# A change to a kernel

A Trainium2 kernel in raw Bass. Each change is traced through the code before it is run; then its result is given, and at the end why.

## The inputs

From the reference program:

~~~python
D_MODEL = 1024
BATCH = 1
SEQ = 512
DEPTH = 1
N_MIXERS = 2
N_ATTN_LAYERS = (DEPTH + N_MIXERS - 1) // N_MIXERS
N_FOURIER_LAYERS = DEPTH // N_MIXERS
N_DIFF_HEADS = 8
DIFF_HEAD_DIM = D_MODEL // N_DIFF_HEADS // 2
DIFF_V_DIM = 2 * DIFF_HEAD_DIM
Q_BLOCK = 128
N_FOURIER_GROUPS = 4
FOURIER_GROUP_DIM = D_MODEL // N_FOURIER_GROUPS
N_EXPERT_GROUPS = 4
EXPERTS_PER_GROUP = 4
N_EXPERTS = N_EXPERT_GROUPS * EXPERTS_PER_GROUP
EXPERT_TOP_K = 2
D_EXPERT = D_MODEL // 2
N_ADA = 6
ADA_INIT_SCALE = 0.5
EPS = 1e-6
DEPTH_2 = 2
N_ATTN_HEADS = 8
HEAD_DIM = D_MODEL // 16
ATTN_DIM = N_ATTN_HEADS * HEAD_DIM
FORGET_BIAS_MEAN = 3.0
POOL_WINDOWS = (2, 4, 8, 16)
N_POOL_GROUPS = len(POOL_WINDOWS)
POOL_GROUP_DIM = D_MODEL // 8
POOL_DIM = N_POOL_GROUPS * POOL_GROUP_DIM
EVEN_IN_DIM = 3 * ATTN_DIM + N_ATTN_HEADS + POOL_DIM
EVEN_MIX_DIM = ATTN_DIM + POOL_DIM
CONV_DIM = D_MODEL
CONV_WIDTH = 31
D_FF = 2816
FFN_CONV_WIDTH = 3
N_EVEN = (DEPTH_2 + 1) // 2
def setup_inputs(seed=0):
    out = dict(first_inputs(seed))
    for name, value in second_inputs(seed + 1).items():
        if name != "x":
            out[name + "_2"] = value
    return out
def setup_inputs(seed=0):
    import zlib
    import numpy as np
    out = dict(_drawn_inputs(seed))
    spreads = {}
    factors = {'norm_mix': 5.969,
     'norm_ffn': 4.306,
     'attn_lam_q1': 200.0,
     'attn_lam_k1': 53.16,
     'attn_lam_q2': 8.0,
     'attn_lam_k2': 8.0,
     'attn_subln': 6.316,
     'router_group_b': 8.0,
     'router_expert_b': 8.0,
     'even_q_norm_g_2': 6.118,
     'even_k_norm_g_2': 4.964,
     'odd_dw_b_2': 3.254,
     'odd_ln_b_2': 6.627,
     'ffn_conv_b_2': 3.172}
    for name, (base, spread) in spreads.items():
        noise = np.random.default_rng([zlib.crc32(name.encode()), seed]).standard_normal(out[name].shape)
        drawn = base * np.exp(spread * noise) if base else spread * noise
        out[name] = __import__('jax').numpy.asarray(drawn.astype(out[name].dtype))
    for name, factor in factors.items():
        out[name] = (out[name] * factor).astype(out[name].dtype)
    return out
~~~

## The kernel

This version passes the check below. Parts that the changes do not touch are left out, as marked.

~~~python
from contextlib import ExitStack
import concourse.bass as bass
from concourse import mybir
F32 = mybir.dt.float32
F32R = mybir.dt.float32r
I32 = mybir.dt.int32
U32 = mybir.dt.uint32
ALU = mybir.AluOpType
ACT = mybir.ActivationFunctionType
AX = mybir.AxisListType
P = 128
T = 512
NT = T // P
D = 1024
KC = D // P
H = 8
DH = 64
NE = 16
NG = 4
# ... lines 20 to 22 left out
FC = FF // P
WIN = (2, 4, 8, 16)
TAPS = 31
SLOTS = 4
AHEAD = 2
RING = 12
# ... lines 29 to 36 left out
POOL_TAPS = 9
# ... lines 38 to 40 left out
class Cols:
    def __init__(self, widths):
        self.at, self.n = {}, 0
        for name, w in widths:
            self.at[name] = (self.n, w)
            self.n += w
# ... lines 47 to 55 stand in the diff
              ("ln_g", KC), ("ln_b", KC), ("dw_w", KC * TAPS), ("ffn_norm", 2 * KC),
              ("ffn_w", 2 * FC * 2 * 3), ("ffn_b", 2 * FC * 2)])
class Stream:
    def __init__(self, sem, name, src, raw, hi, lo, loaded=None, before=0):
        self.src, self.raw, self.hi, self.lo = src, raw, hi, lo
        self.loaded = [sem(f"{name}_loaded{s}") for s in range(SLOTS)] if loaded is None else loaded
        self.before = before
        self.hi_done = sem(f"{name}_hi_done")
        self.lo_done = sem(f"{name}_lo_done")
        self.used = sem(f"{name}_used")
    def load(self, sp, i, c, src_i=None):
        s = c % SLOTS
        j = i if src_i is None else src_i
        src = self.src[j:j + 1, s] if isinstance(j, int) else self.src[bass.ds(j, 1), s]
        sp.wait_ge(self.lo_done, i * SLOTS + (c + 1))
        sp.dma_start(self.raw[:, s, :], src).then_inc(self.loaded[s], 16)
    def split_hi(self, act, i, c):
        s = c % SLOTS
        act.wait_ge(self.loaded[s], i * 16 + (self.before + 16 * (c // SLOTS + 1)))
        act.wait_ge(self.used, i * SLOTS + (c + 1))
        act.activation(self.hi[:, s, :], self.raw[:, s, :], ACT.Copy).then_inc(self.hi_done, 1)
    def split_lo(self, dve, i, c):
        s = c % SLOTS
        dve.wait_ge(self.hi_done, i * SLOTS + (c + 1))
        dve.tensor_tensor(self.lo[:, s, :], self.raw[:, s, :], self.hi[:, s, :].bitcast(F32),
                          ALU.subtract).then_inc(self.lo_done, 1)
    def ready(self, pe, i, c):
        pe.wait_ge(self.lo_done, i * SLOTS + (SLOTS + c + 1))
    def multiplied(self, eng, i, c):
        eng.wait_ge(self.used, i * SLOTS + (SLOTS + c + 1))
    def parts(self, c, k, n=P):
        s = c % SLOTS
        return self.hi[:, s, k * n:(k + 1) * n], self.lo[:, s, k * n:(k + 1) * n]
class ExpertStream:
    def __init__(self, sem, src, ring, hi, lo, loaded):
        self.src, self.ring, self.hi, self.lo = src, ring, hi, lo
# ... lines 92 to 95 left out
    def load(self, sp, base, i, c):
        sp.wait_ge(self.lo_done, base + (c + 1))
        sp.dma_start(self.ring[:, c], self.src[bass.ds(i, 1), c]).then_inc(self.loaded[c][0], 16)
    def split_hi(self, act, base, lap, c):
        loaded, before = self.loaded[c % RING]
        act.wait_ge(loaded, lap * 16 + (before + 16 * (c // RING + 1)))
        act.wait_ge(self.used, base + (c + 1))
        act.activation(self.hi[c % PARTS_M], self.ring[:, c % RING], ACT.Copy).then_inc(self.hi_done, 1)
# ... lines 104 to 113 left out
def build(nc, a, out):
    ctx = ExitStack()
    with ctx:
        def sb(name, shape, dt=F32, stack=ctx):
            return stack.enter_context(nc.sbuf_tensor(name, shape, dt))
        def sem(name):
            return ctx.enter_context(nc.semaphore(name))
        const = sb("const", [P, CONST.n])
        param = sb("param", [P, PARAM.n])
        x = sb("x", [P, KC, T])
        with ExitStack() as st:
            h_hi = sb("h_hi", [P, KC, T], F32R, stack=st)
            h_lo = sb("h_lo", [P, KC, T], F32R, stack=st)
            raw = sb("raw", [P, SLOTS, 1024], stack=st)
        ring = sb("ring", [P, RING, 1024])
        w_hi = sb("w_hi", [P, SLOTS, 1024], F32R)
        w_lo = sb("w_lo", [P, SLOTS, 1024], F32R)
        tmp = sb("tmp", [P, 4, T])
        ones = sb("ones", [P, P])
# ... lines 133 to 142 stand in the diff
        w_r = sb("w_r", [P, KC, NG + NE])
        rounds = sb("rounds", [P, 1], I32)
# ... lines 145 to 151 left out
        at_nm = sb("at_nm", [P, 2, 2])
        at_sum = sb("at_sum", [P, 2, 2])
# ... lines 154 to 159 left out
        o_ssq = sb("o_ssq", [P, NT, H])
        o_std = sb("o_std", [P, NT, H])
# ... lines 162 to 169 stand in the diff
            v = sb("v", [P, NT, D], stack=st)
            hd_qk = sb("hd_qk", [P, 2, 2, T], stack=st)
            at_pt = sb("at_pt", [P, 2, NT, P], stack=st)
            o = sb("o", [P, NT, D], stack=st)
            hd_bias = sb("hd_bias", [P, 2, 2 * T - P], stack=st)
# ... lines 175 to 209 left out
        with ExitStack() as st:
# ... lines 211 to 236 left out
            e_x = [e_x0, sb("e_x1", [P, D], stack=st)]
            e_y = [e_y0, sb("e_y1", [P, D], stack=st)]
        h_dram = nc.dram_tensor("h_dram", (T, D), F32, kind="Internal").ap()
        y_dram = nc.dram_tensor("y_dram", (2 * T, D), F32, kind="Internal").ap()
# ... lines 241 to 251 stand in the diff
        def PR(name, i=0, w=None):
            s = PARAM[name]
            return param[:, s] if w is None else param[:, s.start + i:s.start + i + w]
        def PR_at(name, i, per=1, off=0):
            s = PARAM[name]
            at = i * per + (s.start + off)
            return param[:, at:at + 1] if isinstance(i, int) else param[:, bass.ds(at, 1)]
# ... lines 259 to 269 stand in the diff
                          [(loaded, 16 * A_GROUPS) for loaded in sa.loaded] + [(in_x, 16), (in_const, 16),
# ... lines 271 to 278 stand in the diff
        acc_free, v_mm, v_out = sems("acc_free v_mm v_out")
        lam_step, lam_mm, lam_e = sems("lam_step lam_mm lam_e")
        hd_ready, s_ready, s_free, nm_ready, exp_ready = sems("hd_ready s_ready s_free nm_ready exp_ready")
        r_ready, c_ready, a_ready = sems("r_ready c_ready a_ready")
        tr_ready, pt_ready, o_ready, o_copied, o_squared = sems("tr_ready pt_ready o_ready o_copied o_squared")
        o_std_done, o_r_done, o_scaled, o_last, o_tr = sems("o_std_done o_r_done o_scaled o_last o_tr")
        h32_done, h_turned, h_tok_done, h_stored, router_mm = sems("h32_done h_turned h_tok_done h_stored router_mm")
        route, route_sel, route_exp, rounds_done = sems("route route_sel route_exp rounds_done")
        onehot_done, slots_done, slot_idx, iota_done, idx_ready = sems("onehot_done slots_done slot_idx iota_done idx_ready")
        e_turned, e_hi_done, e_lo_done = sems("e_turned e_hi_done e_lo_done")
        silu_done, hid_done, hid_turned, hid_hi_done, hid_lo_done = sems(
            "silu_done hid_done hid_turned hid_hi_done hid_lo_done")
        y_evicted, scattered, y_free, y_added, y_turned = sems("y_evicted scattered y_free y_added y_turned")
        y_loaded = in_ada
        out_sem = sem("out_sem")
        w2_in, q2_done, q2_sq, q2_rrep, q2_rb, k2_done = sems(
            "w2_in q2_done q2_sq q2_rrep q2_rb k2_done")
        v2_done, zeroed, u2_done = sems("v2_done zeroed u2_done")
        q2_ssq, q2_std, q2_r = lam_mm, o_std_done, o_r_done
        wf_hi_done, wf_done, f_mm, f_copied = lam_e, o_last, v_mm, cond_done
        f_step, f_exp = sems("f_step f_exp")
        c_rows_done, glu_zero = ones_done, rb_copied
        win_step, win_done, mix_step, mixed_done, pool_mm = sems("win_step win_done mix_step mixed_done pool_mm")
        g_hd, g_ck, g_nck, g_s, g_free, g_nm, g_exp, g_r, g_p = sems(
            "g_hd g_ck g_nck g_s g_free g_nm g_exp g_r g_p")
        g_tr, g_pt, g_o, g_hi, g_lo = sems("g_tr g_pt g_o g_hi g_lo")
        tap0, tap1, conv_done, silu2, gv_done, ghi_done, glo_done, down_done = sems(
            "tap0 tap1 conv_done silu2 gv_done ghi_done glo_done down_done")
        diag_done, pe_taps, merged = sems("diag_done pe_taps merged")
        sig_done, glu_done, dve_tap, prod_done, part_step, part_done, centred, ln_silu = sems(
            "sig_done glu_done dve_tap prod_done part_step part_done centred ln_silu")
# ... lines 310 to 337 stand in the diff
                with sp.Fori(0, NE) as i:
                    for c in range(RING):
                        sm.load(sp, r * (12 * NE) + i * 12, i, c)
            sp.wait_ge(y_free, n_rounds * NE + 2)
            for t in range(NT):
                for choice in range(2):
                    row = choice * T + t * P
                    sp.dma_start(y_tok[:, choice, t], y_dram[row:row + P]).then_inc(y_loaded[t], 16)
            for c in range(SLOTS):
                sb_.load(sp, 0, c)
            sp.wait_ge(y_turned, KC)
            sp.dma_start(w_pool[:], a["w_pool"]).then_inc(w2_in, 16)
            sp.dma_start(w_f[:], a["w_f"]).then_inc(w2_in, 16)
# ... lines 351 to 353 left out
            for n, m in enumerate(LAST_FIRST):
                sp.wait_ge(x_new, 6 * KC + n + 1)
                sp.dma_start(out[:, m], x[:, m]).then_inc(out_sem, 16)
            sp.wait_ge(out_sem, 16 * KC)
        @block.scalar
        def _(act):
            norm = [0]
            def rms_square(n, j, k, ready=None, src=x, sem=x_new):
                if j == 0:
                    sqrt_table()
                if ready is not None:
                    act.wait_ge(sem, ready + j + 1)
                act.wait_ge(sq_free, KC * n + j + 1)
                act.activation(tmp[:, j % 4], src[:, k], ACT.Square).then_inc(sq_done, 1)
            def two_squares(ready):
                for j, k in enumerate(LAST_FIRST):
                    if j == 0:
                        sqrt_table()
                    act.wait_ge(x_new, ready + j + 1)
                    for half in range(2):
                        act.wait_ge(sq_free, KC * 2 + 2 * j + half + 1)
# ... lines 375 to 381 stand in the diff
            def split_and_square(stream, i, c0, blocks, n, ready, done=0):
# ... lines 383 to 387 left out
            def rms_std(n):
                act.wait_ge(sq_free, 4 + KC * (n + 1))
                act.activation(std, ps[:, SSQ, 0:P], ACT.Sqrt, bias=C("eps"), scale=1.0 / D).then_inc(std_done, 1)
            def hi_parts(at, bias=None):
                for k in range(KC):
                    act.wait_ge(t_done, at + k + 1)
                    if bias is None:
                        ins = act.activation(h_hi[:, k], tmp[:, k % 4], ACT.Copy)
                    else:
# ... lines 397 to 403 stand in the diff
                    act.wait_ge(in_x1, 16)
# ... lines 405 to 435 stand in the diff
                    act.wait_ge(v_mm, b + 1)
                else:
                    sa.multiplied(act, 0, KC - 1)
                act.activation(v[:, t, n * T:(n + 1) * T], ps[:, b], ACT.Copy).then_inc(v_out, 1)
            sa.split_hi(act, 0, KC + 3)
            def evict_qk(c, bank):
                h, key = (c - KC) // 2, c % 2
# ... lines 443 to 454 stand in the diff
                    act.wait_ge(o_ready, g - 1)
                act.activation(at_pt[:, g % 2], ps[:, 4].rearrange("p (k c) -> p k c", k=NT), ACT.Copy)\
                   .then_inc(pt_ready, 1)
            def squares_of_o(g):
                h, t = g // NT, g % NT
                act.wait_ge(o_copied, g + 1)
                if g >= 2:
                    act.wait_ge(o_squared, g - 1)
                act.activation(junk[:, g % 2], o[:, t, h * P:(h + 1) * P], ACT.Square,
                               accum_out=o_ssq[:, t, h:h + 1]).then_inc(o_squared, 1)
            def root_of_o(h0, h1):
                act.wait_ge(o_squared, NT * h1)
                act.activation(o_std[:, :, h0:h1], o_ssq[:, :, h0:h1], ACT.Sqrt, bias=C("eps"), scale=1.0 / P)\
                   .then_inc(o_std_done, 1)
            def o_hi(h):
                act.wait_ge(o_tr, h + 1)
                act.activation(h_hi[:, h], ps[:, o_bank(h)], ACT.Copy, scale=subln[:, 0:1]).then_inc(hhi_done, 1)
            act.wait_ge(lam_mm, 1)
            act.activation(lam_exp[:], ps[:, RB, LAM_AT:LAM_AT + 2], ACT.Exp).then_inc(lam_e, 1)
# ... lines 474 to 510 stand in the diff
                act.wait_ge(h_turned, t + 1)
                act.activation(h_tok[:, t].rearrange("p (b c) -> p b c", b=2), ps[:, t % 2 * 2:t % 2 * 2 + 2], ACT.Copy)\
# ... lines 513 to 516 left out
            act.activation(r44[:, 1], r44[:, 0], ACT.Exp).then_inc(route_exp, 1)
            act.wait_ge(route_sel, 2)
            act.activation(r4[:, 9], r4[:, 8], ACT.Exp).then_inc(route_exp, 1)
# ... lines 520 to 523 left out
            def expert_tokens_hi(n):
                act.wait_ge(e_turned, n + 3)
                act.activation(e_hi[:].rearrange("p (b k) c -> p b (k c)", b=2), ps[:, 0:2], ACT.Copy).then_inc(e_hi_done, 1)
            def gate_silu(base, c, n):
                sm.multiplied(act, base, c)
                act.wait_ge(hid_done, n + 1)
                act.activation(e_silu[:], ps[:, 2], ACT.Silu).then_inc(silu_done, 1)
            def hidden_hi(n):
                act.wait_ge(hid_turned, n + 2)
                act.activation(hid_hi[:].rearrange("p f c -> p (f c)"), ps[:, 4], ACT.Copy).then_inc(hid_hi_done, 1)
            def evict_y(base, c, n, s):
                sm.multiplied(act, base, c)
                act.wait_ge(y_free, n + 1)
                act.activation(e_y[s][:].rearrange("p (b c) -> p b c", b=2), ps[:, 5:7], ACT.Copy).then_inc(y_evicted, 1)
# ... lines 538 to 593 left out
            act.activation(qk_std[:].rearrange("p k t j -> p (k t j)"), ps[:, SSQ, 0:KC * NT * 2], ACT.Sqrt,
                           bias=C("eps")).then_inc(q2_std, 1)
# ... lines 596 to 612 left out
            def g_exps(i, t):
# ... lines 614 to 616 left out
                act.activation(tmp[:, t % 4, 0:n], tmp[:, t % 4, 0:n], ACT.Exp, bias=at_nm[:, t % 2, 0:1],
                               accum_out=at_sum[:, t % 2, 0:1]).then_inc(g_exp, 1)
# ... lines 619 to 654 left out
            def ffn_act(f, n, t_at, i0, c0):
# ... lines 656 to 658 left out
                def up(it, first):
                    for c in range(SLOTS):
# ... lines 661 to 665 left out
                        act.activation(tmp[:, c], ps[:, c], ACT.Identity,
                                       scale=PR_at("ffn_w", it, 6, 3 * p + (f * 2 + val) * 3 * FC + 2),
                                       bias=PR_at("ffn_b", it, 2, p + (f * 2 + val) * FC)).then_inc(tap0, 1)
# ... lines 669 to 689 left out
            def conv_act(it, first):
                for c in range(SLOTS):
                    if c or not first:
                        sb_.split_hi(act, it + 22, 2 + c + AHEAD)
                    if c % 2:
# ... lines 695 to 699 left out
                        for j in range(PE_TAPS):
                            act.activation(diag[:, p, j], C("ident"), ACT.Copy,
                                           scale=PR_at("dw_w", it, 2 * TAPS, p * TAPS + POOL_TAPS + j))\
                               .then_inc(diag_done, 1)
                        act.wait_ge(glu_done, it * 2 + (2 + p + 1))
                        act.activation(part[:, p], glu[:, p, 0:T], ACT.Copy,
                                       scale=PR_at("dw_w", it, 2 * TAPS, p * TAPS)).then_inc(prod_done, 1)
                        for j in range(1, POOL_TAPS):
                            n = p * (POOL_TAPS - 1) + j - 1
                            act.wait_ge(part_step, it * (2 * POOL_TAPS - 2) + (n + 1))
                            act.activation(prod[:, n % 4], glu[:, p, j:j + T], ACT.Copy,
                                           scale=PR_at("dw_w", it, 2 * TAPS, p * TAPS + j)).then_inc(prod_done, 1)
# ... lines 712 to 725 left out
        def _(pe):
# ... lines 727 to 788 left out
            def qk_part(c, bank, half):
# ... lines 790 to 795 left out
                if half:
                    last.then_inc(sa.used, 1)
            def scores(g):
# ... lines 799 to 801 left out
                if g >= 2:
                    pe.wait_ge(s_free, g - 1)
# ... lines 804 to 808 left out
            def turn(g):
# ... lines 810 to 812 left out
                for k in range(NT):
                    last = pe.transpose(ps[:, 4, k * P:(k + 1) * P], at_p[:, g % 2 * 2, k * P:(k + 1) * P],
                                        C("ident"))
                last.then_inc(tr_ready, 1)
            def values(g):
                h = g // NT
                pe.wait_ge(pt_ready, g + 1)
                if g >= 2:
                    pe.wait_ge(o_copied, g - 1)
# ... lines 822 to 824 left out
                last.then_inc(o_ready, 1)
# ... lines 826 to 837 stand in the diff
            pe.wait_ge(v_out, 1)
            for half in range(2):
                qk_part(KC, 0, half)
            pe.wait_ge(v_out, NT + 3)
            pe.wait_ge(lam_step, 2)
            pe.matmul(ps[:, RB, LAM_AT:LAM_AT + 2], ones[0:DH, :], lam_prod[0:DH, :], start=True, stop=True,
                      skip_group_check=True).then_inc(lam_mm, 1)
            for half in range(2):
                qk_part(KC + 1, 1, half)
            pe.wait_ge(v_out, 2 * NT)
            qk_part(KC + 2, SSQ, 0)
            scores(0)
            scores(1)
            qk_part(KC + 2, SSQ, 1)
            turn(0)
# ... lines 853 to 869 stand in the diff
            two_products(6, 0, 4, lambda k: KC, sa, last_heads)
            for m in range(2, KC):
                sa.ready(pe, 6, m)
                pe.wait_ge(x_new, m - 1)
                for k in range(KC):
                    last = product(ps[:, 4 + m % 2], sa.parts(m, k), k, k == 0, k == KC - 1)
                last.then_inc(sa.used, 1)
                rms_sum(1, m - 2)
            rms_sums(1, first=KC - 2)
            pe.wait_ge(in_param, 48)
# ... lines 880 to 997 left out
            for j in range(KC):
                for half in range(2):
                    pe.wait_ge(sq_done, 2 * KC + 2 * j + half + 1)
# ... lines 1001 to 1019 left out
            for m in range(KC):
                pe.wait_ge(q2_sq, m + 1)
                for t in range(NT):
                    at = (m * NT + t) * 2
                    last = pe.matmul(ps[:, SSQ, at:at + 2], qk_sq[:, m, t * P:(t + 1) * P], C("half"), start=True,
                                     stop=True, skip_group_check=True)
            last.then_inc(q2_ssq, 1)
            pe.wait_ge(wf_done, 1 + 1)
            pe.wait_ge(v2_done, NT)
            for k in range(KC):
                last = product(ps[0:H, 4], (wf_hi[:, k], wf_lo[:, k]), k, k == 0, k == KC - 1)
            last.then_inc(f_mm, 1)
            def turn_logits():
                pe.wait_ge(f_copied, 1 + 1)
                for t in range(NT):
                    last = pe.transpose(ps[:, RB, t * H:(t + 1) * H], fr[0:H, t * P:(t + 1) * P],
                                        const[0:H, CONST["ident"].start:CONST["ident"].start + H])
                last.then_inc(f_mm, 1)
            def running_sum():
# ... lines 1039 to 1045 left out
                last.then_inc(f_mm, 1)
            def turn_sum():
# ... lines 1048 to 1050 left out
                last.then_inc(f_mm, 1)
# ... lines 1052 to 1221 left out
        def _(dve):
            def rms_spread(n, mean=False):
                if mean:
                    dve.wait_ge(sq_free, 4 + KC * (n + 1))
                    dve.tensor_scalar(rstd, ps[:, SSQ, 0:P], 1.0 / D, None, ALU.mult).then_inc(rstd_done, 1)
# ... lines 1227 to 1247 left out
            dve.memset(ones[:], 1.0).then_inc(ones_done, 1)
            dve.sem_inc(sa.lo_done, SLOTS)
            dve.wait_ge(in_param, 32)
            for n in range(2):
# ... lines 1252 to 1270 stand in the diff
                    dve.wait_ge(rb_done, 1)
# ... lines 1272 to 1290 stand in the diff
            dve.tensor_scalar(neg_lam[:, 1:2], neg_lam[:, 0:1], LAM_INIT, None, ALU.subtract).then_inc(lam_step, 1)
            dve.wait_ge(lam_step, 5)
            sa.split_lo(dve, 0, KC + 4)
            def biased(g):
                h, q = g // NT, g % NT
                dve.wait_ge(hd_ready, h + 1)
# ... lines 1297 to 1305 left out
                last.then_inc(s_free, 1)
                dve.wait_ge(s_free, g + 1)
                dve.tensor_scalar(at_nm[:, g % 2], at_m[:, g % 2], -1.0, None, ALU.mult).then_inc(nm_ready, 1)
            def combined(g):
                s = g % 2
                dve.wait_ge(exp_ready, 2 * (g + 1))
                if g >= 2:
                    dve.wait_ge(o_copied, g - 1)
                dve.reciprocal(at_r[:, s], at_sum[:, s]).then_inc(r_ready, 1)
                dve.wait_ge(r_ready, g + 1)
                dve.tensor_scalar(at_c[:, s], at_r[:, s, 1:2], at_sum[:, s, 0:1], neg_lam[:, 1:2], ALU.mult, ALU.mult)\
                   .then_inc(c_ready, 1)
                dve.wait_ge(c_ready, g + 1)
                dve.scalar_tensor_tensor(out=at_p[:, 2 * s], in0=at_p[:, 2 * s + 1], scalar=at_c[:, s, 0:1],
                                         in1=at_p[:, 2 * s], op0=ALU.mult, op1=ALU.add).then_inc(a_ready, 1)
            def copy_o(g):
                h, t = g // NT, g % NT
                dve.wait_ge(o_ready, g + 1)
                dve.tensor_scalar(o[:, t, h * P:(h + 1) * P], ps[:, 5 + g % 2, 0:P], at_r[:, g % 2, 0:1], None, ALU.mult)\
                   .then_inc(o_copied, 1)
# ... lines 1326 to 1331 stand in the diff
                                         in1=h_hi[:, h].bitcast(F32), op0=ALU.mult, op1=ALU.subtract)\
                   .then_inc(hlo_done, 1)
            biased(0)
            biased(1)
            combined(0)
# ... lines 1337 to 1380 stand in the diff
            dve.sem_inc(sm.lo_done, RING)
            rms_spread(1)
            dve.wait_ge(rb_done, 2)
            def norm_chunk(k):
                dve.scalar_tensor_tensor(out=tmp[:, k % 4], in0=x[:, k], scalar=scale2[:, k:k + 1], in1=ps[:, RB],
# ... lines 1386 to 1649 left out
                dve.tensor_tensor(fix16[:, g % 2], w[:, 16:32], C("invcount", 16 * g, 16), ALU.mult).then_inc(mix_step, 1)
# ... lines 1651 to 1724 left out
            def taps_dve(it, p):
                q = it * 2 + p
                own, fresh = ps[:, 4 + p:5 + p], ps[:, RB:RB + 1]
                for n in range(DVE_TAPS):
                    j = POOL_TAPS + PE_TAPS + n
                    src = glu[:, p:p + 1, j:j + T]
# ... lines 1731 to 1773 left out
            for k in range(KC + 2):
                if k < KC:
                    if k >= 4:
                        dve.wait_ge(ln_silu, k - 3)
                    dve.scalar_tensor_tensor(out=tmp[:, k % 4], in0=conv[:, k], scalar=PR("ln_g", k, 1), in1=ps[:, RB],
# ... lines 1779 to 1785 left out
        @block.gpsimd
# ... lines 1787 to 1824 stand in the diff
            pool.wait_ge(rounds_done, 1)
# ... lines 1826 to 1829 left out
            def column(ap, e):
                return ap[:, e:e + 1] if isinstance(e, int) else ap[:, bass.ds(e, 1)]
            def gather(r, e, s, copied):
                pool.wait_ge(e_turned, r * NE + e + 1)
                settle(0)
                pool.tensor_copy(src_e[:, s:s + 1], column(slot_src, e)).then_inc(idx_ready, 1)
# ... lines 1836 to 1839 left out
            def scatter(r, e, s, copied):
                pool.tensor_copy(dst_e[:, s:s + 1], column(slot_dst, e)).then_inc(idx_ready, 1)
# ... lines 1842 to 1874 left out
            def g_stage(i, j, wait=True):
# ... lines 1876 to 1878 left out
                one = (lambda ap, n: ap[:, n]) if isinstance(i, int) else (lambda ap, n: ap[:, bass.ds(n, 1)])
# ... lines 1880 to 1887 left out
            for g in range(NG):
                pool.wait_ge(u2_done, g + 1)
                src, w = u2[:, g], 1
                for d in range(g + 1):
# ... lines 1892 to 1899 left out
                    src, w = dst, 2 * w
# ... lines 1901 to 1965 left out
def kernel(**inputs):
# ... lines 1967 to 1989 left out
    ada = g["ada_w"][0].T.reshape(6, KC, P, D)
# ... lines 1991 to 2015 left out
~~~

## The check

Each version is built for the chip and then run in the instruction-level simulator with its race detector on. The run must end, and the outputs must be finite and agree with the reference within bounds. A version can fail by a data race, a semaphore race, a deadlock, NaN or inf, wrong values, a read of memory that it has not written, or a refusal by the build. The simulator fills memory that was never written with NaN and refuses most reads of bytes that still belong to an earlier tile.

## Change 1, to the kernel above

~~~diff
--- before.py
+++ after.py
@@ -47,9 +47,9 @@
     def __getitem__(self, name):
         a, w = self.at[name]
         return slice(a, a + w)
-CONST = Cols([("ident", P), ("before", P), ("upto", P), ("dist", 2 * T - P), ("causal", P),
+CONST = Cols([("eps", 1), ("one", 1), ("pick", NT * P), ("ident", P), ("before", P), ("upto", P), ("dist", 2 * T - P), ("causal", P),
               ("iota", P), ("slope", H), ("pri", NG), ("tok", NT),
-              ("invcount", NG * 16), ("eps", 1), ("half", 2), ("one", 1), ("pick", NT * P)])
+              ("invcount", NG * 16), ("half", 2)])
 PARAM = Cols([("ada_b", 6 * KC), ("norm_mix", KC), ("norm_ffn", KC), ("norm_final", KC),
               ("subln", 1), ("lam", 4), ("router_b", NG + NE), ("even_norm", KC), ("b_f", H),
               ("q_norm", 1), ("k_norm", 1), ("pool_scale", NG), ("odd_norm", KC), ("dw_b", KC),
@@ -133,10 +133,8 @@
         mod = sb("mod", [P, 6 * KC])
         scale1 = sb("scale1", [P, KC])
         scale2 = sb("scale2", [P, KC])
-        shift_sum = sb("shift_sum", [P, KC])
-        late_sum = sb("late_sum", [P, 2 * KC])
         gain_e = sb("gain_e", [P, KC])
-        scrap = sb("scrap", [P, 1])
+        scrap = sb("scrap", [P, 2])
         at_p = tmp
         junk = sb("junk", [P, 2, P])
         std, rstd = junk[:, 0], junk[:, 1]
@@ -162,8 +160,7 @@
         o_r = sb("o_r", [P, NT, H])
         with ExitStack() as st:
             cond = sb("cond", [P, D], stack=st)
-            ada_pool = sb("ada_pool", [P, 2, D], stack=st)
-            ada_dve = sb("ada_dve", [P, 2, D], stack=st)
+            ada_late = sb("ada_late", [P, SLOTS, D], stack=st)
             rb_kept = sb("rb_kept", [P, T], stack=st)
             with ExitStack() as st2:
                 ada = sb("ada", [P, KC, 2, D], stack=st2)
@@ -241,11 +238,13 @@
         ps = ctx.enter_context(nc.psum_tensor("ps", [P, 8, T], F32))
         SSQ, RB = 7, 6
         def o_bank(h):
-            return SSQ if h < H - 2 else h - (H - 2)
+            return SSQ if h < 5 else h - 5
         LAM_AT = T - 2
         STEPS = NT * H
         CARRY = STEPS - 6
         V_MM = 2 * NT - 1
+        EARLY = CONST["pick"].stop
+        LATE_STEPS = 20
         def C(name, i=0, w=None):
             s = CONST[name]
             return const[:, s] if w is None else const[:, s.start + i:s.start + i + w]
@@ -259,11 +258,10 @@
         sa = Stream(sem, "a", a["w_a"], raw, w_hi, w_lo)
         def sems(names):
             return [sem(n) for n in names.split()]
-        in_const, in_x, in_x1, in_param = sems("in_const in_x in_x1 in_param")
+        in_const, in_x, in_x1, in_param, in_c = sems("in_const in_x in_x1 in_param in_c")
         in_ada = [sem(f"in_ada{f}") for f in range(KC)]
-        in_late_pool = [sem(f"in_late_pool{s}") for s in range(2)]
-        in_late_dve = [sem(f"in_late_dve{s}") for s in range(2)]
-        sb_ = Stream(sem, "b", a["w_b"], raw, w_hi, w_lo, in_late_pool + in_late_dve, 16 * KC)
+        in_late = [sem(f"in_late{s}") for s in range(SLOTS)]
+        sb_ = Stream(sem, "b", a["w_b"], raw, w_hi, w_lo, in_late, 16 * KC)
         fetched = [sem(f"fetched{s}") for s in range(2)]
         sm = ExpertStream(sem, a["w_m"], ring, [w_hi[:, s] for s in range(SLOTS)] + [m_hi[:, s] for s in range(PARTS_M - SLOTS)],
                           [w_lo[:, s] for s in range(SLOTS)] + [m_lo[:, s] for s in range(PARTS_M - SLOTS)],
@@ -271,8 +269,7 @@
                            (in_x1, 16), (in_param, 48)] + [(landed, 16) for landed in in_ada[SLOTS:]])
         ones_done, cond_done = sems("ones_done cond_done")
         ada_step, mod_done, rb_copied = sems("ada_step mod_done rb_copied")
-        shift_mul, shift_row, shift_done = sems("shift_mul shift_row shift_done")
-        late_mul, late_row, late_dve = sems("late_mul late_row late_dve")
+        late_done = sem("late_done")
         x_new, sq_done, sq_free = sems("x_new sq_done sq_free")
         std_done, rstd_done, rms_step, rb_done = sems("std_done rstd_done rms_step rb_done")
         t_done, hhi_done, hlo_done = sems("t_done hhi_done hlo_done")
@@ -310,28 +307,33 @@
         block = ctx.enter_context(nc.Block())
         @block.sync
         def _(sp):
+            sp.dma_start(cond[:], a["c"]).then_inc(in_c, 16)
             sp.dma_start(x[:, 0:KC // 2], a["x"][0]).then_inc(in_x, 16)
             sp.dma_start(x[:, KC // 2:KC], a["x"][1]).then_inc(in_x1, 16)
             sp.dma_start(param[:], a["param"]).then_inc(in_param, 16)
-            sp.dma_start(cond[:], a["c"]).then_inc(in_param, 16)
-            sp.dma_start(const[:], a["const"]).then_inc(in_const, 16)
+            sp.dma_start(const[:, 0:EARLY], a["const"][:, 0:EARLY]).then_inc(in_param, 16)
             for f in range(KC):
                 sp.dma_start(ada[:, f], a["ada_a"][f]).then_inc(in_ada[f], 16)
                 if f < SLOTS:
                     sa.load(sp, 0, f)
+                if f == SLOTS - 1:
+                    sp.dma_start(const[:, EARLY:], a["const"][:, EARLY:]).then_inc(in_const, 16)
+            def load_late(n):
+                if n >= SLOTS:
+                    sp.wait_ge(late_done, n - (SLOTS - 1))
+                sp.dma_start(ada_late[:, n % SLOTS], a["ada_b4"][n]).then_inc(in_late[n % SLOTS], 16)
+            n = 0
+            late = [0] * KC + [0, 0, 0, 0, 1, 2, 2, 1] + [1] * 10 + [0] * 5
+            late[SLOTS + 3] = SLOTS
             for c in range(SLOTS, 4 * KC):
-                sa.load(sp, c // SLOTS, c % SLOTS)
-                j = c - SLOTS
-                if j == 0:
+                sa.load(sp, 0, c)
+                if c == SLOTS:
                     sp.dma_start(w_r[:], a["w_r"]).then_inc(in_param, 16)
-                if j < 2 * KC:
-                    s = j % 2
-                    if j >= 2:
-                        sp.wait_ge(late_row, j - 1)
-                    sp.dma_start(ada_pool[:, s], a["ada_b4"][2 * j]).then_inc(in_late_pool[s], 16)
-                    if j >= 2:
-                        sp.wait_ge(late_dve, j - 1)
-                    sp.dma_start(ada_dve[:, s], a["ada_b4"][2 * j + 1]).then_inc(in_late_dve[s], 16)
+                for _ in range(0 if c >= len(late) else late[c]):
+                    load_late(n)
+                    n += 1
+            for n in range(n, 4 * KC):
+                load_late(n)
             sp.wait_ge(rounds_done, 1)
             n_rounds = sp.value_load(rounds[0:1, 0:1], min_val=1, max_val=NT)
             with sp.Fori(0, n_rounds) as r:
@@ -375,7 +377,7 @@
                         act.activation(tmp[:, (2 * j + half) % 4], x[:, k], ACT.Square,
                                        scale=PR("norm_final", k, 1) if half else 1.0).then_inc(sq_done, 1)
             def sqrt_table():
-                act.activation(scrap[:], ones[:, 0:1], ACT.Sqrt)
+                act.activation(scrap[:, 0:1], ones[:, 0:1], ACT.Sqrt)
             def rms_squares(n, ready=None, src=x, order=range(KC), sem=x_new):
                 for j, k in enumerate(order):
                     rms_square(n, j, k, ready, src, sem)
@@ -397,7 +399,10 @@
                         ins = act.activation(h_hi[:, k], tmp[:, k % 4], ACT.Identity, bias=bias(k))
                     ins.then_inc(hhi_done, 1)
             act.wait_ge(ones_done, 1)
-            act.activation(scrap[:], ones[:, 0:1], ACT.Silu)
+            act.activation(scrap[:, 1:2], ones[:, 0:1], ACT.Silu)
+            act.wait_ge(in_c, 16)
+            act.activation(cond[:], cond[:], ACT.Silu).then_inc(cond_done, 1)
+            sqrt_table()
             act.wait_ge(in_x, 16)
             for k in range(KC):
                 if k == KC // 2:
@@ -405,31 +410,22 @@
                 act.wait_ge(sq_free, k + 1)
                 act.activation(tmp[:, k % 4], x[:, k], ACT.Square).then_inc(sq_done, 1)
             act.wait_ge(in_param, 32)
-            act.activation(cond[:], cond[:], ACT.Silu).then_inc(cond_done, 1)
-            sqrt_table()
-            act.wait_ge(in_const, 16)
             rms_std(0)
             sa.split_hi(act, 0, 0)
-            def sum_late(j):
-                act.wait_ge(late_mul, j + 1)
-                act.activation(ada_pool[:, j % 2], ada_pool[:, j % 2], ACT.Copy, accum_out=late_sum[:, j:j + 1])\
-                   .then_inc(late_row, 1)
             for k in range(KC):
-                act.wait_ge(shift_mul, k + 1)
-                act.activation(ada[:, k, 0], ada[:, k, 0], ACT.Copy, accum_out=shift_sum[:, k:k + 1]).then_inc(shift_row, 1)
-                act.wait_ge(shift_row, k + 1)
-                act.activation(mod[:, k:k + 1], shift_sum[:, k:k + 1], ACT.Identity, bias=PR("ada_b", k, 1))\
-                   .then_inc(shift_done, 1)
-                act.wait_ge(shift_done, k + 1)
                 act.wait_ge(t_done, k + 1)
                 act.activation(h_hi[:, k], tmp[:, k % 4], ACT.Identity, bias=mod[:, k:k + 1]).then_inc(hhi_done, 1)
-                if k >= KC // 2:
-                    sum_late(k - KC // 2)
                 sa.split_hi(act, 0, k + 1)
+            def stage_bias(h):
+                if h >= 2:
+                    act.wait_ge(s_free, NT * (h - 1))
+                act.activation(hd_bias[:, h % 2], C("dist"), ACT.Copy, scale=C("slope", h, 1)).then_inc(hd_ready, 1)
+            act.wait_ge(in_const, 16)
+            act.wait_ge(ada_step, 2 * KC)
             sa.split_hi(act, 0, KC + 1)
-            sum_late(KC // 2)
+            stage_bias(0)
             sa.split_hi(act, 0, KC + 2)
-            sum_late(KC // 2 + 1)
+            stage_bias(1)
             for b in range(2 * NT):
                 n, t = b // NT, b % NT
                 if b < 2 * NT - 1:
@@ -443,12 +439,11 @@
                 sa.multiplied(act, 0, c)
                 act.activation(hd_qk[:, h % 2, key], ps[:, bank], ACT.Copy, scale=1.0 if key else DH ** -0.5)\
                    .then_inc(acc_free, 1)
-            def exps(g):
-                for half in range(2):
-                    act.wait_ge(nm_ready, g + 1)
-                    act.activation(at_p[:, g % 2 * 2 + half], at_p[:, g % 2 * 2 + half], ACT.Exp,
-                                   bias=at_nm[:, g % 2, half:half + 1],
-                                   accum_out=at_sum[:, g % 2, half:half + 1]).then_inc(exp_ready, 1)
+            def exps(g, half):
+                act.wait_ge(nm_ready, g + 1)
+                act.activation(at_p[:, g % 2 * 2 + half], at_p[:, g % 2 * 2 + half], ACT.Exp,
+                               bias=at_nm[:, g % 2, half:half + 1],
+                               accum_out=at_sum[:, g % 2, half:half + 1]).then_inc(exp_ready, 1)
             def evict_turned(g):
                 act.wait_ge(tr_ready, g + 1)
                 if g >= 2:
@@ -474,37 +469,35 @@
             evict_qk(KC, 0)
             sa.split_hi(act, 0, KC + 4)
             evict_qk(KC + 1, 1)
-            sum_late(KC // 2 + 2)
-            exps(0)
+            exps(0, 0)
+            exps(0, 1)
             evict_qk(KC + 2, SSQ)
-            exps(1)
-            sum_late(KC // 2 + 3)
+            exps(1, 0)
+            exps(1, 1)
             evict_turned(0)
             for g in range(STEPS):
-                if g % 2 and g < 2 * KC:
-                    sum_late(KC + g // 2)
-                if g == CARRY:
-                    root_of_o(0, H - 2)
-                if g in (28, 29, 30):
-                    o_hi(2 * (g - 28))
+                if g % NT == 3 and g // NT + 2 < H:
+                    stage_bias(g // NT + 2)
                 if g + 2 < STEPS:
-                    exps(g + 2)
-                if g == 29:
-                    root_of_o(H - 2, H - 1)
-                if g in (28, 29):
-                    o_hi(2 * (g - 28) + 1)
+                    exps(g + 2, 0)
                 if g < CARRY and g % 2:
                     evict_qk(KC + 3 + g // 2, SSQ)
+                if g + 2 < STEPS:
+                    exps(g + 2, 1)
+                if g == 29:
+                    root_of_o(5, 7)
                 if g <= CARRY + 2 and g % 2 == 0:
                     sa.split_hi(act, 0, KC + 3 + g // 2 + AHEAD)
                 if g + 1 < STEPS:
                     evict_turned(g + 1)
-                if g == 30:
-                    o_hi(5)
+                if g >= 27:
+                    o_hi(g - 27)
                 squares_of_o(g)
-            root_of_o(H - 1, H)
-            o_hi(H - 2)
-            o_hi(H - 1)
+                if g == 20:
+                    root_of_o(0, 5)
+            root_of_o(7, 8)
+            for h in range(5, H):
+                o_hi(h)
             split_and_square(sa, 6, 0, KC - AHEAD, 1, 0, 2)
             rms_std(1)
             for t in range(NT):
@@ -826,12 +819,9 @@
             def turn_o(h):
                 if h == 0:
                     pe.wait_ge(acc_free, 2 * H)
-                elif h < H - 2:
+                elif h < 5:
                     pe.wait_ge(hlo_done, KC + h)
-                if h < H - 1:
-                    pe.wait_ge(o_scaled, h + 1)
-                else:
-                    pe.wait_ge(o_last, 1)
+                pe.wait_ge(o_scaled, h + 1)
                 for t in range(NT):
                     last = pe.transpose(ps[:, o_bank(h), t * P:(t + 1) * P], o[:, t, h * P:(h + 1) * P], C("ident"))
                 last.then_inc(o_tr, 1)
@@ -853,17 +843,15 @@
             for g in range(STEPS):
                 if g + 2 < STEPS:
                     scores(g + 2)
-                if g in (28, 29, 30):
-                    turn_o(2 * (g - 28) + 1)
                 if g < CARRY:
                     qk_part(KC + 3 + g // 2, SSQ, g % 2)
                 if g + 1 < STEPS:
                     turn(g + 1)
+                if g >= CARRY:
+                    turn_o(g - CARRY)
                 values(g)
-                if g in (27, 28, 29):
-                    turn_o(2 * (g - 27))
             def last_heads(k):
-                if k == 3:
+                if k == 4:
                     turn_o(H - 1)
             turn_o(H - 2)
             pe.wait_ge(o_copied, STEPS - 1)
@@ -1252,19 +1240,19 @@
                 dve.tensor_tensor(lam_prod[0:DH, n:n + 1], PR("lam", 2 * n, 1)[0:DH], PR("lam", 2 * n + 1, 1)[0:DH],
                                   ALU.mult).then_inc(lam_step, 1)
             dve.tensor_scalar(subln[:], PR("subln"), 1.0 - LAM_INIT, None, ALU.mult).then_inc(lam_step, 1)
-            def late_cols(j):
-                dve.wait_ge(in_late_dve[j % 2], 16 * (j // 2 + 1))
-                dve.tensor_tensor_reduce(out=ada_dve[:, j % 2], in0=ada_dve[:, j % 2], in1=cond[:], scale=1.0,
-                                         scalar=PR("ada_b", 2 * KC + 2 * j + 1, 1), op0=ALU.mult, op1=ALU.add,
-                                         accum_out=mod[:, 2 * KC + 2 * j + 1:2 * KC + 2 * j + 2]).then_inc(late_dve, 1)
+            def column(src, col):
+                return dve.tensor_tensor_reduce(out=src, in0=src, in1=cond[:], scale=1.0, scalar=PR("ada_b", col, 1),
+                                                op0=ALU.mult, op1=ALU.add, accum_out=mod[:, col:col + 1])
+            def late_column(n):
+                dve.wait_ge(in_late[n % SLOTS], 16 * (n // SLOTS + 1))
+                column(ada_late[:, n % SLOTS], 2 * KC + n).then_inc(late_done, 1)
             dve.wait_ge(cond_done, 1)
             rms_spread(0)
             for k in range(KC):
                 dve.wait_ge(in_ada[k], 16)
-                dve.tensor_tensor_reduce(out=ada[:, k, 1], in0=ada[:, k, 1], in1=cond[:], scale=1.0,
-                                         scalar=PR("ada_b", KC + k, 1), op0=ALU.mult, op1=ALU.add,
-                                         accum_out=mod[:, KC + k:KC + k + 1]).then_inc(ada_step, 1)
-                dve.wait_ge(ada_step, k + 1)
+                column(ada[:, k, 1], KC + k).then_inc(ada_step, 1)
+                column(ada[:, k, 0], k).then_inc(ada_step, 1)
+                dve.wait_ge(ada_step, 2 * k + 1)
                 dve.scalar_tensor_tensor(out=scale1[:, k:k + 1], in0=mod[:, KC + k:KC + k + 1], scalar=1.0,
                                          in1=PR("norm_mix", k, 1), op0=ALU.add, op1=ALU.mult).then_inc(mod_done, 1)
                 if k == 0:
@@ -1272,19 +1260,18 @@
                     dve.tensor_copy(rb_kept[:], ps[:, RB]).then_inc(rb_copied, 1)
                     dve.wait_ge(rb_copied, 1)
                 dve.wait_ge(mod_done, k + 1)
+                dve.wait_ge(ada_step, 2 * k + 2)
                 dve.scalar_tensor_tensor(out=tmp[:, k % 4], in0=x[:, k], scalar=scale1[:, k:k + 1], in1=rb_kept[:],
                                          op0=ALU.mult, op1=ALU.mult).then_inc(t_done, 1)
                 sa.split_lo(dve, 0, k)
                 dve.wait_ge(hhi_done, k + 1)
                 dve.scalar_tensor_tensor(out=h_lo[:, k], in0=tmp[:, k % 4], scalar=mod[:, k:k + 1],
                                          in1=h_hi[:, k].bitcast(F32), op0=ALU.add, op1=ALU.subtract).then_inc(hlo_done, 1)
-                if k >= KC // 2:
-                    late_cols(k - KC // 2)
             for c in range(3):
                 sa.split_lo(dve, 0, KC + c)
-                late_cols(KC // 2 + c)
+                late_column(2 * c)
+                late_column(2 * c + 1)
             sa.split_lo(dve, 0, KC + 3)
-            late_cols(KC // 2 + 3)
             dve.wait_ge(lam_e, 1)
             dve.tensor_tensor(neg_lam[:, 0:1], lam_exp[:, 1:2], lam_exp[:, 0:1], ALU.subtract).then_inc(lam_step, 1)
             dve.wait_ge(lam_step, 4)
@@ -1326,6 +1313,11 @@
             def roots_of_o(h0, h1, n):
                 dve.wait_ge(o_std_done, n)
                 dve.reciprocal(o_r[:, :, h0:h1], o_std[:, :, h0:h1]).then_inc(o_r_done, 1)
+                dve.wait_ge(o_r_done, n)
+            def scale_o(h):
+                oh = o[:, :, h * P:(h + 1) * P]
+                dve.wait_ge(o_copied, NT * (h + 1))
+                dve.tensor_tensor(oh, oh, o_r[:, :, h].unsqueeze(2).broadcast_to([P, NT, P]), ALU.mult).then_inc(o_scaled, 1)
             def o_lo(h):
                 dve.wait_ge(hhi_done, KC + h + 1)
                 dve.scalar_tensor_tensor(out=h_lo[:, h], in0=ps[:, o_bank(h)], scalar=subln[:, 0:1],
@@ -1337,44 +1329,40 @@
             for g in range(STEPS):
                 if g + 1 < STEPS:
                     combined(g + 1)
-                if g in (28, 29, 30):
-                    o_lo(2 * (g - 28))
                 if g + 2 < STEPS:
                     biased(g + 2)
-                if g in (28, 29):
-                    o_lo(2 * (g - 28) + 1)
-                if g == CARRY:
-                    roots_of_o(0, H - 2, 1)
-                if g <= CARRY + 2 and g % 2 == 0:
+                if g <= CARRY + 3 and g % 2:
                     sa.split_lo(dve, 0, KC + 3 + g // 2 + AHEAD)
-                if g % 2 and g < 2 * KC:
-                    late_cols(KC + g // 2)
-                if g == 18:
-                    dve.wait_ge(late_row, 2 * KC)
-                    even = mod[:, 2 * KC:6 * KC].rearrange("p (n two) -> p n two", two=2)[:, :, 0]
-                    late_b = PR("ada_b", 2 * KC, 4 * KC).rearrange("p (n two) -> p n two", two=2)[:, :, 0]
-                    dve.tensor_tensor(even, late_sum[:], late_b, ALU.add).then_inc(mod_done, 1)
-                    dve.wait_ge(mod_done, KC + 1)
-                    dve.wait_ge(late_dve, 2 * KC)
-                    dve.scalar_tensor_tensor(out=scale2[:], in0=mod[:, 4 * KC:5 * KC], scalar=1.0, in1=PR("norm_ffn"),
-                                             op0=ALU.add, op1=ALU.mult).then_inc(mod_done, 1)
-                    dve.wait_ge(mod_done, KC + 2)
+                if g < LATE_STEPS and g % 2 == 0:
+                    late_column(6 + g // 2)
+                if g == 21:
+                    roots_of_o(0, 5, 1)
+                if g in (22, 23, 24, 25, 26):
+                    scale_o(g - 22)
                 if g == 30:
-                    roots_of_o(H - 2, H - 1, 2)
+                    roots_of_o(5, 7, 2)
+                    scale_o(5)
+                if g >= 27:
+                    o_lo(g - 27)
                 copy_o(g)
                 if g == 30:
-                    o_lo(5)
-            roots_of_o(H - 1, H, 3)
-            dve.wait_ge(o_r_done, 3)
-            dve.wait_ge(o_copied, STEPS)
-            ot = o[:, :, (H - 1) * P:H * P]
-            dve.tensor_tensor(ot, ot, o_r[:, :, H - 1].unsqueeze(2).broadcast_to([P, NT, P]), ALU.mult).then_inc(o_last, 1)
-            o_lo(H - 2)
-            o_lo(H - 1)
+                    scale_o(6)
+            roots_of_o(7, 8, 3)
+            scale_o(7)
+            for h in range(5, H):
+                o_lo(h)
             for m in range(KC):
                 c = m + AHEAD
                 if SLOTS <= c < 2 * SLOTS:
                     sa.split_lo(dve, 6, c)
+                for n in range(3 if m < 2 else 2):
+                    if m < 7:
+                        late_column(6 + LATE_STEPS // 2 + n + (3 * m if m < 2 else 2 * m + 2))
+                if m == 4:
+                    dve.wait_ge(late_done, 3 * KC)
+                    dve.scalar_tensor_tensor(out=scale2[:], in0=mod[:, 4 * KC:5 * KC], scalar=1.0, in1=PR("norm_ffn"),
+                                             op0=ALU.add, op1=ALU.mult).then_inc(mod_done, 1)
+                    dve.wait_ge(mod_done, KC + 1)
                 sa.multiplied(dve, 6, m)
                 dve.scalar_tensor_tensor(out=x[:, m], in0=ps[:, 4 + m % 2], scalar=mod[:, 2 * KC + m:2 * KC + m + 1],
                                          in1=x[:, m], op0=ALU.mult, op1=ALU.add).then_inc(x_new, 1)
@@ -1787,38 +1775,6 @@
         def _(pool):
             def settle(slot):
                 return pool.tensor_tensor(pool_carrier[:, slot:slot + 1], C("one"), C("one"), ALU.mult)
-            def stage_bias(h):
-                if h >= 2:
-                    pool.wait_ge(s_free, NT * (h - 1))
-                pool.tensor_tensor(hd_bias[:, h % 2], C("dist"), C("slope", h, 1).broadcast_to([P, 2 * T - P]), ALU.mult)\
-                    .then_inc(hd_ready, 1)
-            def multiply_late(j):
-                pool.wait_ge(in_late_pool[j % 2], 16 * (j // 2 + 1))
-                pool.tensor_tensor(ada_pool[:, j % 2], ada_pool[:, j % 2], cond[:], ALU.mult).then_inc(late_mul, 1)
-            pool.wait_ge(cond_done, 1)
-            for f in range(KC):
-                pool.wait_ge(in_ada[f], 16)
-                pool.tensor_tensor(ada[:, f, 0], ada[:, f, 0], cond[:], ALU.mult).then_inc(shift_mul, 1)
-            for j in range(KC // 2):
-                multiply_late(j)
-            pool.wait_ge(in_const, 16)
-            pool.wait_ge(ada_step, KC)
-            pool.wait_ge(shift_done, KC)
-            stage_bias(0)
-            stage_bias(1)
-            for j in range(KC // 2, KC):
-                multiply_late(j)
-            for h in range(2, H):
-                if h < 6:
-                    multiply_late(2 * h + 4)
-                    multiply_late(2 * h + 5)
-                stage_bias(h)
-            pool.wait_ge(o_r_done, 1)
-            for h in range(H - 1):
-                if h == H - 2:
-                    pool.wait_ge(o_r_done, 2)
-                oh = o[:, :, h * P:(h + 1) * P]
-                pool.tensor_tensor(oh, oh, o_r[:, :, h].unsqueeze(2).broadcast_to([P, NT, P]), ALU.mult).then_inc(o_scaled, 1)
             pool.sem_inc(idx_ready, 1)
             pool.sem_inc(y_free, 2)
             pool.wait_ge(h_stored, 16 * NT)
~~~

### Trace

1. Hunks in order.
- `CONST` is reordered: `eps`, `one`, `pick` come first.
- `shift_sum` and `late_sum` go; `scrap` grows to two columns.
- `ada_pool` and `ada_dve` (2·D each) become `ada_late` (4·D).
- `o_bank` puts heads 0-4 on bank 7 and heads 5-7 on banks 0-2. `EARLY` and `LATE_STEPS` are new.
- Semaphores: `in_c`, `in_late`, `late_done` arrive; the shift and late-row ones go.
- Sync queue: `cond` first, const in two parts, `load_late`, and `sa.load(sp, 0, c)`.
- ACT: silu earlier, `stage_bias` moved here, `exps` halved, `o_hi` moved.
- PE: `turn_o` moved to g = 26..31 and after.
- DVE: `column`, `late_column`, `scale_o`, new places for `o_lo`.
- Pool: bias, late multiplies and scaling removed.

2. Space: `ada_late` is 4·D, equal to the two removed 2·D buffers. `shift_sum` and `late_sum` free 24 columns and `scrap` adds one. No growth.

3. Early constants. `EARLY` = 1 + 1 + 512 = 514. `in_param` gets 16 from `param` and 16 from the early const part, then 16 from `w_r`: 48, which matches `pe.wait_ge(in_param, 48)`. Could `w_r` supply part of the 32? It is issued after `sa.load(sp, 0, 4)`, which waits for `lo_done` 5, and DVE passes `in_param` 32 before its first `split_lo`. It cannot. `rms_std(0)` reads `eps` after ACT's wait for 32. `cond` has its own semaphore, waited on by ACT before the silu; DVE waits for `cond_done`.

4. Late part of const. ACT waits for `in_const` 16 before `stage_bias(0)` reads `dist` and `slope`. Pool no longer waits for it, but its first remaining wait is `h_stored`, which lies downstream of that attention work. That closes.

5. `load_late` counts. `late` has 8 + 8 + 10 + 5 = 31 entries with `late[7] = 4`.
- c=7 loads n=0..3 without a wait.
- c=12 loads n=4 after `late_done` 1; DVE gives that after `split_lo(8)`.
- c=13 loads 5 and 6 (waits 2, 3); c=14 loads 7 and 8 (4, 5); c=15 loads 9 (6).
- c=16..25 load 10..19. At c=16 the wait is 7, column 6 at DVE g=0, whose data n=6 came at c=13. At c=25 the load needs chunk 21 split (g=17) and n=19 needs `late_done` 16, column 15 at g=18.
- n=20..31 follow c=31, which needs `split_lo(27)` at g=29.

Is there a cycle? None: each column's data is issued before the wait that needs that column.

6. Columns after the loop. m=0 gives 16-18, m=1 gives 19-21, m=2 gives 22-23, and m=6 gives 30-31, 32 in all. `scale2` at m=4 waits for `late_done` 24, reached at m=2. `mod_done` reaches KC+1 rather than KC+2; any reader of KC+2 would stand in lines left out.

7. First-norm loop on DVE. Per k two `ada_step` increments; `scale1` waits for 2k+1, and the chunk multiply waits for 2k+2, so `t_done` follows both columns. ACT's `bias=mod[:, k:k+1]` comes after `t_done`. ACT waits for `ada_step` 16 before it writes `hd_bias`, so bytes shared with `ada` would be safe.

8. `stage_bias` on ACT. At g=3 it stages h=2 after `s_free` 4; `biased(3)` runs at DVE g=1. `biased(8)` at DVE g=6 needs `hd_ready` 3. At g=23 it stages h=7 after `s_free` 24, with `biased(23)` at DVE g=21. No cycle.

9. Head norms. `root_of_o(0, 5)` after ACT's `squares_of_o(20)` waits for 20 squares, heads 0-4. DVE inverts at g=21 and scales heads 0-4 at g=22..26; head 4 needs `o_copied` 20. `root_of_o(5, 7)` at ACT g=29 needs 28 squares, already issued. DVE takes it at g=30 with `scale_o(5)` and `scale_o(6)`. Head 7 follows the loop.

10. Transposes. `turn_o(0)` waits for `acc_free` 16: three evictions before the loop and thirteen at odd g < 26. `turn_o(1)` at PE g=27 waits for `hlo_done` 9, from `o_lo(0)` at DVE g=27. That needs `o_hi(0)` at ACT g=27, which needs `exps(29)` and `evict_turned(28)`; DVE issued `biased(29)` and `combined(28)` before it. `turn_o(5)` at g=31 waits for `o_scaled` 6, given at DVE g=30 after `biased(30)`. `turn_o(7)` runs at k==4 and needs `scale_o(7)`, which precedes `o_lo(5)` on DVE. No deadlock shows. The score banks stand in lines left out.

11. The weight loads. The old line was `sa.load(sp, c // SLOTS, c % SLOTS)`; the new one is `sa.load(sp, 0, c)`. Do they mean the same? Inside `load`, `s = c % SLOTS`. The wait is `i * SLOTS + (c + 1)`: for chunk 4, 4+1 in the old form and 0+5 in the new. The wait, slot and semaphore agree.

12. The source does not. `j = i if src_i is None else src_i`, then `self.src[j:j + 1, s]`. Old chunk 4: `src[1:2, 0]`. New chunk 4: `src[0:1, 0]`, the block of chunk 0. A middle trip, chunk 17: old `src[4:5, 1]`, new `src[0:1, 1]`. The last, chunk 31: old `src[7:8, 3]`, new `src[0:1, 3]`. Does another line supply the row? `src_i` is not passed, and the printed `load` is unchanged and complete. Every chunk from 4 on repeats chunks 0-3.

13. Effect. `split_hi` and `split_lo` take whatever stands in `raw`, and `split_hi`'s waits for the loads (16·(c//4 + 1)) are met, so nothing stops. V chunks 4-7 repeat 0-3, the query and key chunks 8-23 hold V weights, and the output projection chunks 24-31 do too. The source has the same shape and is in bounds, with finite data. The attention update added to `x` by `scalar_tensor_tensor` is therefore finite and wrong.

14. Weighing. The slot, semaphore and head schedules close on the printed lines. The source row in `sa.load(sp, 0, c)` is wrong on every schedule and raises no error by itself. The forecast is a run that ends with finite outputs that disagree with the reference. An unseen bank or `mod_done` reader is the lesser possibility.

Verdict before the run: it gives wrong values (chance of passing: 3 in 100).

### Result

The version deadlocked.

~~~text
DeadlockException: Deadlock detected!
simulate(): machine quiescent with 18 timeline(s) still parked — deadlock:
  core 0 I-11329: parked on SemWait { wait: SyncWait { sync_type: semaphore, id: 205, ant_name: Some("k2_done"), wait_mode: sem_ge_imm, wait_value: Some(8), wait_reg: None }, receive_overhead_ns: 8 }
  core 0 I-11569: parked on SemWait { wait: SyncWait { sync_type: semaphore, id: 125, ant_name: Some("b_lo_done"), wait_mode: sem_ge_reg, wait_value: None, wait_reg: Some("SP_tmp_364") }, receive_overhead_ns: 0 }
  core 0 I-1532: parked on SemWait { wait: SyncWait { sync_type: semaphore, id: 149, ant_name: Some("v_mm"), wait_mode: sem_ge_imm, wait_value: Some(8), wait_reg: None }, receive_overhead_ns: 8 }
  core 0 I-5568: parked on SemWait { wait: SyncWait { sync_type: semaphore, id: 170, ant_name: Some("o_last"), wait_mode: sem_ge_imm, wait_value: Some(2), wait_reg: None }, receive_overhead_ns: 12 }
  core 0 I-9441: parked on SemWait { wait: SyncWait { sync_type: semaphore, id: 124, ant_name: Some("b_hi_done"), wait_mode: sem_ge_imm, wait_value: Some(15), wait_reg: None }, receive_overhead_ns: 7 }
[cut]
~~~

## Trying a fix

I-5568 waits for `o_last` 2. `wf_done` is another name for `o_last`, so this matches PE's printed `pe.wait_ge(wf_done, 1 + 1)`. Before the change, head 7's scaling supplied the first increment and the gate weights likely the second. Now `scale_o(7)` increments `o_scaled`, and nothing printed increments `o_last`. PE therefore never issues the `f_mm` products; `f_mm` is `v_mm`, left at 7, so I-1532's wait for 8 hangs too. The other lines shown, from a cut message, are likely downstream. A repair must restore the base of 1. One increment after `scale_o(7)` also serves any left-out reader of `wf_done`, unlike lowering the printed wait. The shared `o_std_done` and `o_r_done` still reach 3. Separately, step 12's wrong source row is real: `sa.load(sp, 0, c)` always reads row 0 and needs `c // SLOTS`.

~~~diff
--- before.py
+++ after.py
@@ -327,5 +327,5 @@
             late[SLOTS + 3] = SLOTS
             for c in range(SLOTS, 4 * KC):
-                sa.load(sp, 0, c)
+                sa.load(sp, c // SLOTS, c % SLOTS)
                 if c == SLOTS:
                     sp.dma_start(w_r[:], a["w_r"]).then_inc(in_param, 16)
@@ -1350,4 +1350,5 @@
             roots_of_o(7, 8, 3)
             scale_o(7)
+            dve.sem_inc(o_last, 1)
             for h in range(5, H):
                 o_lo(h)
~~~

`o_last` regains its base of 1, so the gate weights' increment brings PE's wait to 2, and both increments are counted by that wait. The load keeps its slot, its wait of c + 1 and its semaphore, and reads rows 1 to 7 again. No space is added. What remains is risk in left-out lines: a reader of `mod_done` KC + 2, or a constant packed in the old column order. A pass is the likelier outcome. Chance of passing: 77 in 100.

The patched version passed the check.

The run confirms both hunks together, neither alone; the patched version was not run on a chip. It cures both faults and gives up only the change's rewrite of the load call. "A repair must restore the base of 1" is too strong: with no increment of `o_last` left from attention, the printed wait could become `pe.wait_ge(wf_done, 1)`. That the gate weights supply the other increment, and that `wf_done` may have further readers, were guesses at left-out lines.

## Why change 1 failed

The deciding rule is in the code: a semaphore under two names has one count, and a wait on either name includes what the other name's users added. The `1 + 1` was one inherited increment plus one later. Before the change the removed `.then_inc(o_last, 1)` on head 7's scaling protected the wait.

The second fault's rule is that a wait orders a load but does not choose its source: in `load`, `i` picks both the wait and the row unless `src_i` is passed.

A chip would hang too: the count is in the program, and the Trainium skill's page on debugging hangs lists unsatisfiable semaphore waits as a cause. Not run on a chip.

The trace in hindsight. Step 1 recorded that the shift and late-row semaphores go but not that `o_last` loses its increment, and no step visited its alias. Step 9 ended at "Head 7 follows the loop", and step 10 concluded "No deadlock shows" after following the head transposes of attention. Step 14 then said that the semaphore schedules close. The unstated assumption was that a semaphore which attention no longer uses has no other user. The printed alias line and `pe.wait_ge(wf_done, 1 + 1)`, set against the removed `.then_inc(o_last, 1)`, showed otherwise.

The second fault, steps 11 to 13, stands as read from the code. The patched version restores `sa.load(sp, c // SLOTS, c % SLOTS)`. The fault raises no stop, and the failing run never reached a comparison, so its wrong values were never seen in a run. Step 14 ranked it first because the missing increment was not counted. Its forecast of a run that ends, and the verdict of wrong values, were therefore false: the run stopped in the deadlock.

To carry over. When a change removes an increment of a semaphore, look up every name bound to that semaphore and recount each later wait whose constant includes the removed increment.
